# A change to a kernel

A Trainium2 kernel in Tile for eight cores. Each change is traced through the code before it is run; then its result is given, and at the end why.

## The inputs

From the reference program:

~~~python
D_MODEL = 1024
BATCH = 1
SEQ = 512
DEPTH = 2
DEC_BATCH = 1
DEC_SEQ = 1024
PAST_LEN = 128
HEAD_DIM = 64
A_HEADS = 8
A_KV_HEADS = 2
A_GROUP = A_HEADS // A_KV_HEADS
WINDOW = 128
BLOCK = 128
N_BUCKETS = 32
MAX_DIST = 128
B_HEADS = 4
B_NOPE = 64
B_ROPE = 32
B_V = 64
Q_RANK = 192
KV_RANK = 128
ROPE_THETA = 10000.0
Q_BLOCK = 128
C_HEADS = 4
GRID_W = 64
KH_MAX = 8
KW = 16
A_W = A_HEADS * HEAD_DIM
A_KV_W = A_KV_HEADS * HEAD_DIM
B_W = B_HEADS * B_V
C_W = C_HEADS * HEAD_DIM
MIX_W = A_W + B_W + C_W
IN_SIZES = (A_W, A_KV_W, A_KV_W, A_W,
            Q_RANK, KV_RANK, B_ROPE, B_W,
            C_W, C_W, C_W, C_W)
IN_W = sum(IN_SIZES)
DEEPNORM_ALPHA = (2 * DEPTH) ** 0.25
DEEPNORM_BETA = (8 * DEPTH) ** -0.25
LN_EPS = 1e-5
RMS_EPS = 1e-6
NEG = -1e30
kernel_name = 'hybrid_parallel_heads_encoder'
_drawn_inputs = setup_float32
def setup_float32(seed: int = 0) -> dict:
    key = jax.random.key(0)
    ks = jax.random.split(key, 20)
    f32 = jnp.float32
    nrm = lambda k, shape: jax.random.normal(k, shape, dtype=f32)
    col_scale = jnp.concatenate([
        jnp.full((n,), DEEPNORM_BETA if i in (2, 10) else 1.0, dtype=f32)
        for i, n in enumerate(IN_SIZES)])
    return {
        'x_prompt': nrm(ks[0], (BATCH, SEQ, D_MODEL)),
        'x_sample': nrm(ks[1], (DEC_BATCH, DEC_SEQ, D_MODEL)),
        'ln_in_g': 1.0 + 0.02 * nrm(ks[2], (D_MODEL,)),
        'ln_in_b': 0.02 * nrm(ks[3], (D_MODEL,)),
        't5_table': 0.1 * nrm(ks[4], (N_BUCKETS, A_HEADS)),
        'w_in': nrm(ks[5], (DEPTH, D_MODEL, IN_W)) * (D_MODEL ** -0.5) * col_scale,
        'w_uq': nrm(ks[6], (DEPTH, Q_RANK, B_HEADS * (B_NOPE + B_ROPE))) * (Q_RANK ** -0.5),
        'q_norm_g': 1.0 + 0.02 * nrm(ks[7], (DEPTH, Q_RANK)),
        'kv_norm_g': 1.0 + 0.02 * nrm(ks[8], (DEPTH, KV_RANK)),
        'w_uk': nrm(ks[9], (DEPTH, KV_RANK, B_HEADS * B_NOPE)) * (KV_RANK ** -0.5),
        'w_uv': nrm(ks[10], (DEPTH, KV_RANK, B_HEADS * B_V)) * (KV_RANK ** -0.5) * DEEPNORM_BETA,
        'sink': 0.5 * nrm(ks[11], (DEPTH, A_HEADS)),
        'rpb': 0.1 * nrm(ks[12], (DEPTH, C_HEADS, 2 * KH_MAX - 1, 2 * KW - 1)),
        'w_out': nrm(ks[13], (DEPTH, MIX_W, D_MODEL)) * (MIX_W ** -0.5) * DEEPNORM_BETA,
        'ln_g': 1.0 + 0.02 * nrm(ks[14], (DEPTH, D_MODEL)),
        'ln_b': 0.02 * nrm(ks[15], (DEPTH, D_MODEL)),
    }
def setup_float32(seed=0):
    import zlib
    import numpy as np
    out = dict(_drawn_inputs(seed))
    spreads = {}
    factors = {'ln_in_g': 2.79,
     'ln_in_b': 2.975,
     't5_table': 8.0,
     'w_uq': 7.892,
     'q_norm_g': 8.0,
     'kv_norm_g': 8.0,
     'w_uk': 8.0,
     'w_uv': 6.987,
     'sink': 64.0,
     'rpb': 8.0,
     'w_out': 3.045}
    for name, (base, spread) in spreads.items():
        noise = np.random.default_rng([zlib.crc32(name.encode()), seed]).standard_normal(out[name].shape)
        drawn = base * np.exp(spread * noise) if base else spread * noise
        out[name] = __import__('jax').numpy.asarray(drawn.astype(out[name].dtype))
    for name, factor in factors.items():
        out[name] = (out[name] * factor).astype(out[name].dtype)
    return out
def setup_inputs():
    return {k: jnp.asarray(v).astype(jnp.bfloat16) for k, v in setup_float32(0).items()}
~~~

## The kernel

This version passes the check below. Parts that the changes do not touch are left out, as marked.

~~~python
import math
import numpy as np
import concourse.bass as bass
from concourse import mybir
from concourse.libnrt import PhysicalAddress, get_dma_mask_from_physical, logical_to_physical_core_id
F32 = mybir.dt.float32
F16 = mybir.dt.float16
BF16 = mybir.dt.bfloat16
ALU = mybir.AluOpType
ACT = mybir.ActivationFunctionType
AX = mybir.AxisListType
NEG = -1e30
DEPTH = 2
ALPHA = (2 * DEPTH) ** 0.25
LN_EPS = 1e-5
RMS_EPS = 1e-6
SCALE_B = 96.0 ** -0.5
GROUPS = [list(range(8))]
TOK = (("s", 128, 0), ("p", 64, 128))
def input_shard_spec():
    ax = ("core_a", "core_b", "hbm")
    return {"x_prompt": (None, ax, None), "x_sample": (None, ax, None)}
def _bucket(rel):
    n = np.abs(rel)
    nf = np.maximum(n, 1).astype(np.float32)
    large = 8 + (np.log(nf / np.float32(8)) / np.float32(math.log(16.0)) * np.float32(8)).astype(np.int32)
    large = np.minimum(large, 15)
    return np.where(rel > 0, 16, 0) + np.where(n < 8, n, large)
def _consts():
    c = {}
# ... lines 31 to 51 left out
    for i in range(8):
        st = 2 * min(max(i - 2, 0), 3)
        for a in range(2):
            r = 2 * i + a
            r0 = min(max(r - 4, 0), 8)
            for j in range(10):
                rm[i, a, :, j, :] = out if r0 <= st + j < r0 + 8 else True
    c["maskC"] = rm.reshape(8, 128, 640)[:, ::-1] * np.float32(-NEG)
    mp = np.broadcast_to(out[None, ::-1, None, :], (2, 64, 8, 64)).reshape(128, 512)
    c["maskCp"] = mp * np.float32(-NEG)
    return c
def kernel(tc, ins, outs):
    import ml_dtypes
    nc = tc.nc
    cst = _consts()
    inl = lambda a, dt, n: nc.inline_tensor(np.ascontiguousarray(a.astype(dt)), name=n)
    bf = ml_dtypes.bfloat16
    d_t5oh = inl(cst["t5oh"], bf, "c_t5oh")
# ... lines 70 to 78 left out
    V, S, P, T = nc.vector, nc.scalar, nc.gpsimd, nc.tensor
    I32 = mybir.dt.int32
    RB = "R p f -> S p R f"
    with (
        tc.sbuf_pool(name="const", bufs=1) as cp,
        tc.sbuf_pool(name="small", bufs=2) as sp,
        tc.sbuf_pool(name="weights", bufs=1) as wpn,
        tc.sbuf_pool(name="work", bufs=1) as wp,
        tc.psum_pool(name="psS", bufs=2) as psS,
        tc.psum_pool(name="psM", bufs=2) as psM,
        tc.psum_pool(name="psT", bufs=2) as psT,
        tc.tile_pool(name="dram", bufs=1, space=bass.MemoryType.DRAM) as dp,
    ):
        def mm():
            return psM.tile([128, 512], F32, name="mm")
        def load(name, shape, dt, src, eng=nc.sync, pool=None, **kw):
            t = (pool or cp).tile(shape, dt, name=name, **kw)
            eng.dma_start(out=t[:], in_=src)
            return t
        xin = {}
        for n, m, _ in TOK:
            src = ins["x_sample" if n == "s" else "x_prompt"]
            xin[n] = load(f"xin_{n}", [m, 1024], BF16, src[0, :, :], pool=wp, tag={"s": "cvw", "p": "ckp"}[n])
        gb = wp.tile([54, 128], BF16, name="gb")
# ... lines 103 to 105 left out
        t5 = wp.tile([33, 8], BF16, name="t5")
# ... lines 107 to 119 left out
        def after(inst, dep):
            tc.add_manual_dep(inst.ins, dep.ins.name, mybir.DependencyInfo(mybir.DependencyClass.Sync, mybir.DependencyReason.DATA))
        chunks = {"kv": (512, 768), "ckv": (2144, 2656), "b": (1280, 1888), "q": (0, 512), "cq": (1888, 2144), "ag": (768, 1280), "cg": (2656, 2912)}
        def load_win(l, names, w, behind=None):
            wsrc = ins["w_in"][l, :, :].rearrange("(k p) c -> p k c", p=128)
            for nme in names:
                a, b = chunks[nme]
                t = wpn.tile([128, 8, b - a], BF16, name=f"w_{nme}")
                i = nc.sync.dma_start(out=t[:], in_=wsrc[:, :, a:b])
                if behind is not None:
                    after(i, behind)
                w[nme] = (t, a)
            return w
        def load_wout(l, behind):
            r = []
            for j, nme in enumerate(("q", "ag")):
                t = wpn.tile([128, 8, 512], BF16, name=f"w_{nme}")
                after(nc.sync.dma_start(out=t[:], in_=ins["w_out"][l, :, j * 512:(j + 1) * 512].rearrange("(k p) c -> p k c", p=128)), behind)
                r.append(t)
            return r
        win0 = load_win(0, ("b", "kv", "ckv"), {})
        rpn = wp.tile([24, 8, 64], BF16, name="rpn", tag="kw")
        V.memset(rpn[:], 0.0)
        nc.gpsimd.dma_start(out=rpn[4:19, :, 0:31], in_=ins["rpb"][:, :, :, :].rearrange("l h r c -> r (l h) c"))
        dC = dp.tile([8, 24, 64], BF16, name="dC")
        rope = load("rope", [128, 2, 192], F32, d_rope[bass.ds(pid, 1), :, :].rearrange("o p (z c) -> (o p) z c", z=2))
        wuqs = cp.tile([128, 2, 2, 384], BF16, name="wuq")
        nc.sync.dma_start(out=wuqs[:, 0, :, :], in_=ins["w_uq"][:, 0:128, :].rearrange("l p c -> p l c"))
        nc.sync.dma_start(out=wuqs[0:64, 1, :, :], in_=ins["w_uq"][:, 128:192, :].rearrange("l p c -> p l c"))
        wks = load("wuk", [128, 2, 256], BF16, ins["w_uk"][:, :, :].rearrange("l p c -> p l c"), nc.sync, wp)
        wuvs = load("wuv", [128, 2, 256], BF16, ins["w_uv"][:, :, :].rearrange("l p c -> p l c"), nc.sync)
        sk16 = load("sink", [128, 16], BF16, ins["sink"][:, :].rearrange("(o l) n -> o (l n)", o=1).to_broadcast([128, 16]), nc.sync)
        nc.sync.dma_start(out=dC[:, :, :].rearrange("a r c -> r a c"), in_=rpn[:])
        load_win(0, ("q", "cq"), win0)
        maskC_ = load("maskC", [128, 640], BF16, d_maskC[bass.ds(pid, 1), :, :].rearrange("o p c -> (o p) c"), pool=wp)
        maskC = maskC_[:]
        id32 = cp.tile([128, 128], F32, name="id32")
        V.tensor_copy(id32[:], idbf)
        id16 = cp.tile([128, 128], F16, name="id16")
        V.tensor_copy(id16[:], idbf)
        wuqr, wukd = [], []
        def permute_w(l):
            wr = cp.tile([128, 2, 2, 4, 32], BF16, name=f"wuqr{l}")
            for k, kk in ((0, 128), (1, 64)):
                wv_ = wuqs[0:kk, k, l, :].rearrange("p (h d) -> p h d", h=4)
                P.tensor_copy(wr[0:kk, k, 0, :, :], wv_[:, :, 64:96])
                P.tensor_copy(wr[0:kk, k, 1, :, 0:16], wv_[:, :, 80:96])
                P.tensor_copy(wr[0:kk, k, 1, :, 16:32], wv_[:, :, 64:80])
            wuqr.append(wr)
            wd = cp.tile([128, 4, 2, 64], BF16, name=f"wukd{l}")
            for e in range(2):
                P.tensor_copy(wd[:, :, e, :], wks[:, l, :].rearrange("p (h d) -> p h d", h=4))
            wukd.append(wd)
        ones = cp.tile([128, 128], F32, name="ones")
        v_ones = V.memset(ones[:], 1.0 / 1024)
        zero4 = cp.tile([128, 4], F32, name="zero4")
        V.memset(zero4[:], 0.0)
        ocol = {}
        for v in (192, 128):
            ocol[v] = cp.tile([128, 1], F32, name=f"ocol{v}")
            V.memset(ocol[v][:], 1.0 / v)
        def rsqrt(r, v, iv, av):
            c = 0.703952253
            V.tensor_single_scalar(iv, v.bitcast(I32), 1, op=ALU.logical_shift_right)
            V.tensor_scalar(r.bitcast(I32), iv, -1.0, float(0x5F1FFFF9), op0=ALU.mult, op1=ALU.add)
            for a, b, m in ((-c, 2.38924456 * c, 1), (-0.5, 1.5, 1)):
                V.tensor_tensor(av, r, r, op=ALU.mult)
                V.scalar_tensor_tensor(av, av, a, v, op0=ALU.mult, op1=ALU.mult)
                V.scalar_tensor_tensor(r, av, b, r, op0=ALU.add, op1=ALU.mult)
        def rsqrt_act(r, v):
            V.reciprocal(r, v)
            S.activation(r, r, ACT.Sqrt)
        def early_table(func, behind):
            d = sp.tile([128, 1], F32, name="dummy")
            after(S.activation(d[:], ones[:, 0:1], func), behind)
        def warm(n, dep):
            ps = mm()
            for i in range(n):
                after(T.matmul(ps[:, 0:128], idbf, pack[:, 0:128], start=True, stop=True), dep)
        def spread(ps_ap, colS, colP, p0):
            T.transpose(ps_ap[:, 0:128], colS.to_broadcast([128, 128]), id32[:])
            T.transpose(ps_ap[:, 128:192], colP[p0:p0 + 64, :].to_broadcast([64, 128]), id32[p0:p0 + 64, p0:p0 + 64])
        def colzero(ps):
            T.matmul(ps[:, 0:4], id32[:], zero4[:], start=True, stop=False)
        def colsum(ps, c, src, k, one, stop=False):
            T.matmul(ps[:, c:c + 1], src[0:k, 0:128], one[0:k, :], start=False, stop=False)
            T.matmul(ps[:, c + 1:c + 2], src[0:k, 64:192], one[0:k, :], start=False, stop=stop)
        gbT = cp.tile([128, 54], F32, name="gbT")
        x = cp.tile([128, 8, 192], F32, name="x")
        gcol = {-1: (0, 8), 0: (16, 32), 1: (24, 40)}
        xt = {}
        def new_x():
            xt["h"] = wp.tile([128, 8, 192], F16, name="xh")
            xt["l"] = wp.tile([128, 8, 192], F16, name="xl")
        def normalize(l, centred, R):
            g0, b0 = gcol[l]
            for j in range(4):
                t = wp.tile([128, 2, 192], F32, name="lnt", tag="tmp", bufs=3)
                V.tensor_tensor(t[:], centred(j, t), R[:, None, :].to_broadcast([128, 2, 192]), op=ALU.mult)
                for k in (2 * j, 2 * j + 1):
                    g, b = gbT[:, g0 + k:g0 + k + 1], gbT[:, b0 + k:b0 + k + 1]
                    S.activation(xt["h"][:, k, :], t[:, k % 2, :], ACT.Identity, scale=g, bias=b)
                    P.tensor_scalar(x[:, k, :], t[:, k % 2, :], g, b, op0=ALU.mult, op1=ALU.add)
            for j in range(4):
                sl = slice(2 * j, 2 * j + 2)
                V.tensor_tensor(xt["l"][:, sl, :], x[:, sl, :], xt["h"][:, sl, :], op=ALU.subtract)
        v5 = wp.tile([8, 1024], BF16, name="v5", tag="Q2")
        for i in range(2):
            ps = psM.tile([128, 512], F32, name="mm")
            T.matmul(ps[0:8, :], t5[:], t5oh[:, i * 512:(i + 1) * 512], start=True, stop=True)
            S.mul(v5[:, i * 512:(i + 1) * 512], ps[0:8, :], -1.0)
        d5 = dp.tile([8, 1024], BF16, name="d5")
        nc.sync.dma_start(out=d5[:, :], in_=v5[:])
        b5 = d5[:, :]
        early_table(ACT.Sqrt, v_ones)
        pts = psT.tile([128, 1024], BF16, name="tp")
        ptp = psT.tile([128, 1024], BF16, name="tp")
# ... lines 237 to 241 left out
        mv = sp.tile([128, 2, 2], F32, name="ln_mv")
        V.memset(mv[:], 1.0)
        for z, (n, m, _) in enumerate(TOK):
            st = sp.tile([128, 2, 6], F32, name="ln_st")
            for i in range(2):
                V.bn_stats(out=st[0:m, i, :], in_=xin[n][:, i * 512:(i + 1) * 512])
            V.bn_aggr(out=mv[0:m, z, :], in_=st[0:m, :, :].rearrange("p a b -> p (a b)"))
        V.tensor_copy(gbT[:, 0:16], ptp[:, 512:528])
        r4 = sp.tile([128, 2], F32, name="ln_r4")
        rv = sp.tile([128, 2], F32, name="ln_v2")
# ... lines 252 to 256 left out
        rn = wp.tile([128, 2, 192], F32, name="rn", tag="qrt")
        S.copy(rn[:], bc[:, 0:384].rearrange("p (z t) -> p z t", z=2))
        warm(28, v_add)
        new_x()
        def centred(j, t):
            for o, m, ps in ((0, 128, pts), (128, 64, ptp)):
                V.tensor_tensor(t[:, :, o:o + m], ps[:, 2 * j * m:(2 * j + 2) * m].rearrange("p (k t) -> p k t", k=2),
                                rn[:, 1:2, o:o + m].to_broadcast([128, 2, m]), op=ALU.subtract)
            return t[:]
        normalize(-1, centred, rn[:, 0, :])
        def late_consts():
            pt = psT.tile([128, 1024], BF16, name="tp")
            T.transpose(pt[:, 0:54], gb[:], idbf[0:54, 0:54])
            V.tensor_copy(gbT[:, 16:54], pt[:, 16:54])
            V.tensor_scalar_mul(gbT[:, 50:54], gbT[:, 50:54], SCALE_B)
        biasA = cp.tile([128, 8, 385], BF16, name="biasA")
        biasAp = cp.tile([128, 4, 321], BF16, name="biasAp")
        def skew(base, off, n_q, n_h, h_stride, n_k):
            return bass.AP(tensor=base.tensor, offset=base.offset + off, ap=[[1, n_q], [h_stride, n_h], [1, n_k]])
        bC = dC[:, :, :]
        def load_biasC(l):
            bc_ = cp.tile([128, 4, 640], BF16, name="biasC")
            bcp_ = cp.tile([128, 2, 512], BF16, name="biasCp")
            nc.sync.dma_start(out=bc_[:], in_=skew(bC, uP * 128 + (l * 6144 + 80), 128, 4, 1536, 640))
            for e in range(2):
                nc.sync.dma_start(out=bcp_[e * 64:(e + 1) * 64, :, :],
                                  in_=skew(bC, (11 - pid) * 64 + (l * 6144 + e * 1536 + 15 - 63), 64, 2, 3072, 512))
            return bc_, bcp_
        biasC, biasCp = load_biasC(0)
        load_win(0, ("cg", "ag"), win0)
        def masks_C(eng, behind=None):
            for b, m, n in ((biasC, maskC, 4), (biasCp, maskCp, 2)):
                for h in range(n):
                    i = eng.tensor_tensor(b[:, h, :], m, b[:, h, :], op=ALU.subtract)
                    if behind is not None:
                        after(i, behind)
        cnt = [0]
        def evac(out, in_):
            cnt[0] += 1
            (S.copy if cnt[0] % 3 else V.tensor_copy)(out, in_)
        for l in range(DEPTH):
            if l == 0:
                WD = win0
            else:
                WD = load_win(l, chunks, {}, qt_done)
            hp = l == 0
            xh, xl = xt["h"], xt["l"]
            def W(k, a, b):
                for t, c0 in WD.values():
                    if c0 <= a and b <= c0 + t.shape[2]:
                        return t[:, k, a - c0:b - c0]
                raise KeyError((a, b))
            permute_w(l)
            wb = WD["b"][0]
            wmix = wp.tile([128, 8, 128], BF16, name="wmix", tag="ckw")
            P.tensor_copy(wmix[:, :, 0:64], wb[:, :, 128:192])
            P.tensor_copy(wmix[:, :, 64:96], wb[:, :, 320:352])
            P.tensor_copy(wmix[:, :, 96:112], wb[:, :, 336:352])
            P.tensor_copy(wmix[:, :, 112:128], wb[:, :, 320:336])
            def projT(ps_ap, lhs_of_k, hl=False):
                for k in range(8):
                    i = T.matmul(ps_ap, lhs_of_k(k), xh[:, k, :], start=k == 0, stop=k == 7 and not hl)
                    if hl:
                        i = T.matmul(ps_ap, lhs_of_k(k), xl[:, k, :], start=False, stop=k == 7)
                return i
            snd1 = wp.tile([128, 960], F16, name="snd1")
            nv = 512 if hp else 256
            g1 = wp.tile([128, 8, 960], F16, name="g1")
            sndp = wp.tile([64, 384 + nv], F16, name="sndp")
            gp = wp.tile([128, 8, 384 + nv], F16, name="gp")
            snd2 = wp.tile([128, 1536 + nv], F16, name="snd2")
            g2 = wp.tile([128, 8, 1536 + nv], F16, name="g2")
            if l == 0:
                late_consts()
            pl = psS.tile([128, 1024], F32, name="S")
            pA, pB, pC = pl[:, 0:192], pl[:, 192:384], pl[:, 512:704]
            for i, xx in enumerate((xh, xl)):
                for k in range(8):
                    f, e = i == 0 and k == 0, i == 1 and k == 7
                    T.matmul(pC, W(k, 1472, 1600), xx[:, k, :], start=f, stop=e)
                    T.matmul(pA, W(k, 1280, 1408), xx[:, k, :], start=f, stop=False)
                    T.matmul(pB, wmix[:, k, :], xx[:, k, :], start=False, stop=e)
            sq = wp.tile([128, 3, 192], F32, name="sq3")
            cn = wp.tile([128, 3, 192], F32, name="cn", tag="og")
# ... lines 341 to 344 left out
            st = psT.tile([128, 512], F32, name="tp")
            colzero(st)
            colsum(st, 2, sq[:, 2, :], 128, ocol[128])
            colsum(st, 0, sq[:, 0, :], 128, ocol[192])
            colsum(st, 0, sq[:, 1, :], 64, ocol[192], True)
            vv = sp.tile([128, 4], F32, name="rms_v")
            V.tensor_scalar_add(vv[:], st[:, 0:4], RMS_EPS)
            rr = sp.tile([128, 4], F32, name="rms_r")
            ri = sp.tile([128, 4], I32, name="rs_i")
            ra = sp.tile([128, 4], F32, name="rs_a")
            X1 = snd2[:, 0:768].rearrange("p (h t) -> p h t", h=4)
            X2 = snd2[:, 768:1536].rearrange("p (h t) -> p h t", h=4)
            krt = wp.tile([128, 2, 192], F32, name="krt", tag="gtB")
            rsqrt(rr[:], vv[:], ri[:], ra[:])
            V.tensor_tensor(krt[64:96, 0, :], cn[64:96, 1, :], rope[64:96, 0, :], op=ALU.mult)
            V.tensor_tensor(krt[64:96, 1, :], cn[96:128, 1, :], rope[96:128, 1, :], op=ALU.mult)
            V.tensor_tensor(krt[64:96, 0, :], krt[64:96, 0, :], krt[64:96, 1, :], op=ALU.add)
            krb = krt[64:96, 0:1, :].to_broadcast([32, 4, 192])
            P.tensor_copy(X2[64:96, :, :], krb)
            kl1 = wp.tile([128, 192], F16, name="kl1", tag="qt")
            P.tensor_tensor(kl1[96:128, :], krt[64:96, 0, :], X2[64:96, 0, :], op=ALU.subtract)
            P.tensor_copy(X2[96:128, :, :], kl1[96:128, None, :].to_broadcast([32, 4, 192]))
            bc = psT.tile([128, 512], F32, name="tp")
            spread(bc[:, 192:384], rr[:, 2:3], rr[:, 3:4], 64)
            spread(bc[:, 0:192], rr[:, 0:1], rr[:, 1:2], 64)
            lc = lambda c: gbT[:, c + l:c + l + 1]
            ch = wp.tile([128, 3, 192], F16, name="ch")
            cl = wp.tile([128, 3, 192], F16, name="cl")
            V.scalar_tensor_tensor(cn[:, 2, :], cn[:, 2, :], lc(48), bc[:, 192:384], op0=ALU.mult, op1=ALU.mult)
            S.copy(ch[:, 2, :], cn[:, 2, :])
            V.tensor_tensor(cl[:, 2, :], cn[:, 2, :], ch[:, 2, :], op=ALU.subtract)
            V.scalar_tensor_tensor(cn[:, 0, :], cn[:, 0, :], lc(50), bc[:, 0:192], op0=ALU.mult, op1=ALU.mult)
            V.scalar_tensor_tensor(cn[0:64, 1, :], cn[0:64, 1, :], lc(52)[0:64, :], bc[0:64, 0:192], op0=ALU.mult, op1=ALU.mult)
            S.copy(ch[:, 0:2, :], cn[:, 0:2, :])
            V.tensor_tensor(cl[:, 0:2, :], cn[:, 0:2, :], ch[:, 0:2, :], op=ALU.subtract)
            ta = psS.tile([128, 2, 512], F32, name="S")
# ... lines 381 to 396 left out
            for h0 in (0, 2):
                ps = mm()
                for h in (h0, h0 + 1):
                    for j, c in enumerate((ch, cl)):
                        up = T.matmul(ps[:, (h - h0) * 192:(h - h0 + 1) * 192], wukd[l][:, h, :, :], c[:, 2, :], start=j == 0, stop=j == 1)
                if l == 0 and h0 == 0:
                    after(nc.sync.dma_start(out=biasA[:, :, 0:384], in_=skew(b5, uA * 128 + (256 - 127), 128, 8, 1024, 384)), up)
                    for e in range(2):
                        after(nc.sync.dma_start(out=biasAp[e * 64:(e + 1) * 64, :, 0:320], in_=skew(b5, uP * 64 + (256 - 63 + e * 1024), 64, 4, 2048, 320)), up)
                pv = ps[:, 0:384].rearrange("p (h t) -> p h t", h=2)
                S.copy(X1[:, h0:h0 + 2, :], pv)
                V.tensor_tensor(X2[0:64, h0:h0 + 2, :], pv[0:64], X1[0:64, h0:h0 + 2, :], op=ALU.subtract)
            for n, m, o in TOK:
                ps = mm()
                for j, c in enumerate((ch, cl)):
                    T.matmul(ps[0:m, 0:256], c[:, 2, o:o + m], wuvs[:, l, :], start=j == 0, stop=j == 1)
                dst = snd2[:, 1536:1536 + nv] if n == "s" else sndp[:, 384:384 + nv]
                S.copy(dst[:, 0:256], ps[0:m, 0:256])
                if hp:
# ... lines 416 to 421 left out
            def four(blocks):
                ps = psS.tile([128, 2, 512], F32, name="S")
                for i, (a, hl) in enumerate(blocks):
                    out = ps[:, i // 2, (i % 2) * 192:(i % 2) * 192 + 192]
                    projT(out, lambda k: W(k, a, a + 128), hl=hl)
                return ps[:, :, 0:384]
            aq = wp.tile([128, 4, 192], F16, name="aq")
            ps = psS.tile([128, 2, 512], F32, name="S")
# ... lines 430 to 437 left out
            gtA = wp.tile([128, 6, 192], F16, name="gtA")
            gtB = wp.tile([128, 2, 192], F32, name="gtB")
            def silu2(dst, ps, nz):
                th = wp.tile([128, 2, 384], F32, name="th", tag="sq3")
                S.activation(th[:, 0:nz, :], ps, ACT.Tanh, scale=0.5)
                V.scalar_tensor_tensor(dst, th[:, 0:nz, :], 1.0, ps, op0=ALU.add, op1=ALU.mult)
            cq = wp.tile([128, 2, 128], F16, name="cq")
            qbd = wp.tile([128, 2, 2, 64], F16, name="qbd")
# ... lines 446 to 452 left out
            Q1 = wp.tile([128, 4, 192], F16, name="Q1")
            Q2 = wp.tile([128, 4, 192], F16, name="Q2")
            kcs = [(0, 128, ch), (0, 128, cl), (1, 64, ch), (1, 64, cl)]
            ps = mm()
            for j in range(2):
                for i, (k, kk, c) in enumerate(kcs):
                    for e in range(2):
                        h = 2 * j + e
                        T.matmul(ps[e * 64:(e + 1) * 64, j * 192:(j + 1) * 192], wuqs[0:kk, k, l, h * 96:h * 96 + 64], c[0:kk, k, :], start=i == 0, stop=i == 3)
            pv = ps[:, 0:384].rearrange("p (j t) -> p j t", j=2)
            qt = wp.tile([128, 2, 192], F16, name="qt")
# ... lines 464 to 470 left out
            for z in range(2):
                for i, (k, kk, c) in enumerate(kcs):
                    T.matmul(ps[:, z * 192:(z + 1) * 192], wuqr[l][0:kk, k, z, :, :], c[0:kk, k, :], start=i == 0, stop=i == 3)
            qrt = wp.tile([128, 2, 192], F32, name="qrt")
            V.tensor_tensor(qrt[:], ps[:, 0:384].rearrange("p (z t) -> p z t", z=2), rope[:], op=ALU.mult)
            for h in range(4):
                sl = slice(32 * h, 32 * h + 32)
                V.tensor_tensor(Q2[64:96, h, :], qrt[sl, 0, :], qrt[sl, 1, :], op=ALU.add)
            P.tensor_copy(Q2[96:128, :, :], Q2[64:96, :, :])
            silu2(gtA[:, 0:4, :].rearrange("p (z b) t -> p z (b t)", z=2), four([(768 + 128 * i, False) for i in range(4)]), 2)
            silu2(gtB[:].rearrange("p b t -> p (b t)")[:, None, :], four([(1632, hp), (1760, hp)])[:, 0:1, :], 1)
            if l == 0:
                masks_C(V)
# ... lines 484 to 487 left out
            kw = wp.tile([128, 385], F16, name="kw")
            V.tensor_copy(kw[:, 0:384].rearrange("p (s t) -> p s t", s=3), g1[:, bass.ds(sA, 3), 0:128])
            V.memset(kw[:, 384:385], 0.0)
            vw = wp.tile([128, 3, 128], F16, name="vw")
            S.copy(vw[:], g1[:, bass.ds(sA, 3), 576:704])
            ckw = wp.tile([128, 2, 5, 128], F16, name="ckw")
            for b in range(2):
                S.copy(ckw[:, b, :, :], g1[:, bass.ds(sP, 5), 192 + b * 192:320 + b * 192])
            cvw = wp.tile([128, 5, 256], F16, name="cvw")
            P.tensor_copy(cvw[:], g1[:, bass.ds(sP, 5), 704:960])
            kwp = wp.tile([128, 321], F16, name="kwp")
            V.tensor_copy(kwp[:, 0:320].rearrange("p (s t) -> p s t", s=5), g1[:, bass.ds(sP, 5), 128:192])
            V.memset(kwp[:, 320:321], 0.0)
            ckp = wp.tile([128, 2, 8, 64], F16, name="ckp")
            for b in range(2):
                P.tensor_copy(ckp[:, b, :, :], g1[:, :, 192 + b * 192 + 128:192 + b * 192 + 192])
            vwp = wp.tile([128, 3, 128], F16, name="vwp", tag="qt")
            def move_p():
                for i in range(5):
                    V.tensor_copy(vwp[(i % 2) * 64:(i % 2) * 64 + 64, i // 2, :], gp[0:64, bass.ds(sP + i, 1), 0:128].rearrange("p o f -> p (o f)"))
                V.tensor_copy(gp[64:128, 0::2, 128:384 + nv], gp[0:64, 1::2, 128:384 + nv])
            og = wp.tile([128, 10, 192], F16, name="og")
            def prob(w):
                return wp.tile([128, 1024], F16, name="pr", bufs=3)
            turn = [0]
            def smax(ps_ap, bias_ap, nm, den, pr_ap, w):
                if bias_ap is not None:
                    turn[0] += 1
                    sc = wp.tile([128, 640], F32, name="sc", tag=("xh", "xl", "sq3")[turn[0] % 3])
                    V.tensor_tensor_reduce(out=sc[:, 0:w], in0=ps_ap, in1=bias_ap, scale=1.0, scalar=-NEG, op0=ALU.add, op1=ALU.min, accum_out=nm)
                    S.activation(pr_ap, sc[:, 0:w], ACT.Exp, bias=nm, scale=-1.0, accum_out=den)
                else:
                    V.tensor_reduce(out=nm, in_=ps_ap, axis=AX.X, op=ALU.max, negate=True)
                    S.activation(pr_ap, ps_ap, ACT.Exp, bias=nm, scale=1.0, accum_out=den)
            def scale_rows(a, den, eng=P):
                rd = sp.tile([128, 1], F32, name="rd", bufs=6)
                V.reciprocal(rd[:], den[:, 0:1])
                eng.tensor_scalar(a, a, rd[:], 0.5, op0=ALU.mult, op1=ALU.mult)
            def cols():
                return [sp.tile([128, 2], F32, name=k, bufs=6) for k in ("nm", "den")]
            def transposes(u, chunks_):
                pt = psT.tile([128, 1024], F16, name="tp")
                n = len(chunks_)
                for i, (a, b) in enumerate(chunks_):
                    T.transpose(pt[0:b - a, i * 128:(i + 1) * 128], u["pr"][:, a:b], id16[:])
                pT = wp.tile([128, 8, 128], F16, name="pT", bufs=3)
                full = [i for i, (a, b) in enumerate(chunks_) if b - a == 128]
                evac(pT[:, 0:len(full), :].rearrange("p c q -> p (c q)"), pt[:, 0:128 * len(full)])
                if len(full) < n:
                    evac(pT[0:64, n - 1, :], pt[0:64, 128 * (n - 1):128 * n])
                u["pT"] = pT
            acc = {}
            def done(po, c0, nb, sl):
                w = sl.stop - sl.start
                pv = po[:, 0:nb * w].rearrange("p (c t) -> p c t", c=nb)
                if c0 == 4:
                    t = wp.tile([128, 384], F32, name="tmp", bufs=3)
# ... lines 545 to 554 left out
            def a_unit(b):
                u = {}
                def s1():
                    u["ps"] = ps = psS.tile([128, 2, 512], F32, name="S")
                    for g in range(2):
                        T.matmul(ps[:, g, 0:385], aq[g * 64:(g + 1) * 64, b, sS], kw[g * 64:(g + 1) * 64, :], start=True, stop=True)
                def s2():
                    u["pr"] = pr = prob(0)
                    for g in range(2):
                        nm, den = cols()
                        smax(u["ps"][:, g, 0:385], biasA[:, g * 4 + b, :], nm[:, 0:1], den[:, 0:1], pr[:, g * 512:g * 512 + 385], 385)
                        scale_rows(pr[:, g * 512:g * 512 + 384], den)
                def s3():
                    transposes(u, [(g * 512 + i * 128, g * 512 + i * 128 + 128) for g in range(2) for i in range(3)])
# ... lines 569 to 583 left out
            def c_unit(h):
                u = {}
                e, b = h % 2, h // 2
                def s1():
                    u["ps"] = ps = psS.tile([128, 1024], F32, name="S")
                    q_ = cq[e * 64:e * 64 + 64, b, :]
                    T.matmul(ps[:, 0:512], q_, ckw[e * 64:e * 64 + 64, b, 0:4, :], start=True, stop=True)
                    T.matmul(ps[:, 512:640], q_, ckw[e * 64:e * 64 + 64, b, 4, :], start=True, stop=True)
                def s2():
                    nm, den = cols()
                    u["pr"] = pr = prob(0)
                    smax(u["ps"][:, 0:640], biasC[:, h, :], nm[:, 0:1], den[:, 0:1], pr[:, 0:640], 640)
                    scale_rows(pr[:, 0:640], den)
                def s3():
                    transposes(u, [(i * 128, i * 128 + 128) for i in range(5)])
# ... lines 599 to 612 left out
            def ap_unit(i_):
                u = {}
                g, t = i_ // 2, i_ % 2
                def s1():
                    u["ps"] = ps = psS.tile([128, 1024], F32, name="S")
                    for e in range(2):
                        T.matmul(ps[e * 64:(e + 1) * 64, 0:321], aq[g * 64:(g + 1) * 64, 2 * t + e, sQ], kwp[g * 64:(g + 1) * 64, :], start=True, stop=True)
                def s2():
                    nm, den = cols()
                    u["pr"] = pr = prob(0)
                    smax(u["ps"][:, 0:321], biasAp[:, i_, :], nm[:, 0:1], den[:, 0:1], pr[:, 0:321], 321)
                    scale_rows(pr[:, 0:320], den)
                def s3():
                    transposes(u, [(0, 128), (128, 256), (256, 320)])
                def s4():
                    if i_ == 0:
                        acc["Ap"] = mm()
                    po = acc["Ap"]
                    for i in range(3):
                        kk = 128 if i < 2 else 64
                        for e in range(2):
                            T.matmul(po[e * 64:(e + 1) * 64, i_ * 64:(i_ + 1) * 64], vwp[0:kk, i, g * 64:(g + 1) * 64],
                                     u["pT"][0:kk, i, e * 64:(e + 1) * 64], start=i == 0, stop=i == 2)
                    if i_ == 3:
                        done(po, 0, 4, sQ)
                return s1, s2, s3, s4
            def cp_unit(b):
                u = {}
                def s1():
                    u["ps"] = ps = psS.tile([128, 1024], F32, name="S")
                    T.matmul(ps[:, 0:512], qbd[:, b, :, :], ckp[:, b, :, :], start=True, stop=True)
                def s2():
                    nm, den = cols()
                    u["pr"] = pr = prob(0)
                    smax(u["ps"][:, 0:512], biasCp[:, b, :], nm[:, 0:1], den[:, 0:1], pr[:, 0:512], 512)
                    scale_rows(pr[:, 0:512], den)
                def s3():
                    transposes(u, [(i * 128, i * 128 + 128) for i in range(4)])
                def s4():
                    if b == 0:
                        acc["Cp"] = mm()
                    po = acc["Cp"]
                    for i in range(4):
                        for e in range(2):
                            h = 2 * b + e
                            T.matmul(po[e * 64:(e + 1) * 64, b * 64:(b + 1) * 64], gp[:, 2 * i, 128 + h * 64:192 + h * 64],
                                     u["pT"][:, i, e * 64:(e + 1) * 64], start=i == 0, stop=i == 3)
                    if b == 1:
                        done(po, 6, 2, sQ)
                return s1, s2, s3, s4
            nhl = 2 if hp else 1
            def b_unit(h):
                u = {}
                def s1():
                    u["ps"] = ps = psS.tile([128, 1024], F32, name="S")
                    for j, q_ in enumerate((Q1, Q2)):
                        for c in range(2):
                            T.matmul(ps[:, c * 512:(c + 1) * 512], q_[:, h, sS], g2[:, c * 4:c * 4 + 4, j * 768 + h * 192:j * 768 + h * 192 + 128], start=j == 0, stop=j == 1)
                def s2():
                    nm, den = cols()
                    u["pr"] = pr = prob(0)
                    smax(u["ps"][:], None, nm[:, 0:1], den[:, 0:1], pr[:], 1024)
                    scale_rows(pr[:], den, V)
                def s3():
                    transposes(u, [(i * 128, i * 128 + 128) for i in range(8)])
                def s4():
                    if h == 0:
                        acc["B"] = mm()
                    if h % 2 == 0:
                        acc["pT"] = u["pT"]
                        return
                    po = acc["B"]
                    for i in range(8):
                        for j in range(nhl):
                            for e, pT in enumerate((acc["pT"], u["pT"])):
                                hh = h - 1 + e
                                T.matmul(po[e * 64:(e + 1) * 64, (h // 2) * 128:(h // 2) * 128 + 128],
                                         g2[:, i, 1536 + j * 256 + hh * 64:1600 + j * 256 + hh * 64], pT[:, i, :],
                                         start=i == 0 and j == 0, stop=i == 7 and j == nhl - 1)
                    if h == 3:
                        done(po, 4, 2, sS)
                return s1, s2, s3, s4
            def bp_unit(t):
                u = {}
                def s1():
                    u["ps"] = ps = psS.tile([128, 1024], F32, name="S")
                    for j, q_ in enumerate((Q1, Q2)):
                        for e in range(2):
                            h = 2 * t + e
                            T.matmul(ps[e * 64:(e + 1) * 64, 0:512], q_[:, h, sQ], g2[:, :, j * 768 + h * 192 + 128:j * 768 + h * 192 + 192], start=j == 0, stop=j == 1)
                def s2():
                    nm, den = cols()
                    u["pr"] = pr = prob(0)
                    smax(u["ps"][:, 0:512], None, nm[:, 0:1], den[:, 0:1], pr[:, 0:512], 512)
                    scale_rows(pr[:, 0:512], den)
                def s3():
                    transposes(u, [(i * 128, i * 128 + 128) for i in range(4)])
                def s4():
                    if t == 0:
                        acc["Bp"] = mm()
                    po = acc["Bp"]
                    for i in range(4):
                        for j in range(nhl):
                            for e in range(2):
                                h = 2 * t + e
                                T.matmul(po[e * 64:(e + 1) * 64, t * 64:(t + 1) * 64], gp[:, 2 * i, 384 + j * 256 + h * 64:448 + j * 256 + h * 64],
                                         u["pT"][:, i, e * 64:(e + 1) * 64], start=i == 0 and j == 0, stop=i == 3 and j == nhl - 1)
                    if t == 1:
                        done(po, 4, 2, sQ)
                return s1, s2, s3, s4
            def run(units, fill={}):
                nu = len(units)
                for i in range(nu + 3):
                    if i < nu:
                        units[i][0]()
                    if 0 <= i - 2 < nu:
                        units[i - 2][2]()
                    if i < nu:
                        units[i][1]()
                    for f in fill.get(i, []):
                        f()
                    if 0 <= i - 3 < nu:
                        units[i - 3][3]()
            uA_, uC = [a_unit(b) for b in range(4)], [c_unit(h) for h in range(4)]
            uB, uBp = [b_unit(h) for h in range(4)], [bp_unit(t) for t in range(2)]
            uAp, uCp = [ap_unit(i) for i in range(4)], [cp_unit(b) for b in range(2)]
            sample = uB[0:2] + uC[0:2] + uB[2:4] + uC[2:4]
            prompt = uAp[0:2] + uBp[0:1] + uAp[2:4] + uBp[1:2] + uCp
            WO = load_wout(l, qt_done)
            if l == DEPTH - 1:
# ... lines 743 to 745 left out
                ida = wp.tile([128, 128], F32, name="ida", tag="wuk")
                V.tensor_scalar_mul(ida[:], id32[:], ALPHA)
                res = {}
                def project(n, m, o, tags):
                    st = sp.tile([128, 2, 6], F32, name="ln_st")
                    if n == "s":
                        pj = [psS.tile([128, 2, 512], F32, name="S")[:, 0, :] for j in range(2)]
                    else:
                        ps = psS.tile([128, 2, 512], F32, name="S")
                        pj = [ps[:, 0, :], ps[:, 1, :]]
                    for j in range(2):
                        for i in range(4):
                            T.matmul(pj[j][0:m, i * 128:(i + 1) * 128], x[:, j * 4 + i, o:o + m], ida[:], start=i == 0, stop=False)
                    for c0, c1 in ((0, 6), (6, 8)):
                        for j in range(2):
                            for c in range(c0, c1):
                                last = T.matmul(pj[j][0:m, :], og[:, c, o:o + m], WO[j][:, c, :], start=False, stop=c == 7)
                    for j in range(2):
                        V.bn_stats(out=st[0:m, j, :], in_=pj[j][0:m, :])
                    mv = sp.tile([128, 2], F32, name="ln_mv2")
                    V.bn_aggr(out=mv[0:m, :], in_=st[0:m, :, :].rearrange("p a b -> p (a b)"))
                    rr = sp.tile([128, 1], F32, name="ln_rr")
                    rv = sp.tile([128, 1], F32, name="ln_rv")
                    ri = sp.tile([128, 1], I32, name="ln_ri")
                    ra = sp.tile([128, 1], F32, name="ln_ra")
                    V.tensor_scalar_add(rv[0:m], mv[0:m, 1:2], LN_EPS)
                    if n == "s":
                        early_table(ACT.Sqrt, last)
                        rsqrt_act(rr[0:m], rv[0:m])
                    else:
                        rsqrt(rr[0:m], rv[0:m], ri[0:m], ra[0:m])
                    t = wpn.tile([m, 1024], F32, name="xtok", tag=tags[0])
                    out = wpn.tile([m, 1024], BF16, name="xo_" + n, tag=tags[1])
                    for j in range(2):
                        sl = slice(j * 512, (j + 1) * 512)
                        V.scalar_tensor_tensor(t[:, sl], pj[j][0:m, :], mv[0:m, 0:1], gl[0:m, sl], op0=ALU.subtract, op1=ALU.mult)
                        V.scalar_tensor_tensor(out[:, sl], t[:, sl], rr[0:m], bl[0:m, sl], op0=ALU.mult, op1=ALU.add)
                    res[n] = out
                def send(n, m, src, groups):
                    land = [pool.tile([m, q1 - q0 + 1, 1024], BF16, name=f"every_{n}{q0}", tag=tag) for q0, q1, pool, tag in groups]
                    out = outs[1 if n == "s" else 0][0, :, :].rearrange("(r p) f -> p r f", p=m)
                    parts = [slice(0, 512), slice(512, 1024)] if n == "s" else [slice(0, 1024)]
                    for h in parts:
                        nc.sync.dma_start(out=out[:, 0, h], in_=src[:, h], cond=pid == 0)
                    with tc.collective(replica_groups=GROUPS, shared_outs=[t[:] for t in land], sems=len(groups) * len(parts), stream="b" if n == "s" else None) as cc:
                        for arm in tc.SwitchCoreId([mybir.EngineType.Pool]):
                            rank = arm.logical % 8
                            phys = [logical_to_physical_core_id(arm.logical - rank + q, arm.node_id_4) for q in range(8)]
                            root = PhysicalAddress.from_phys(phys[0], node_id=arm.node_id_4)
                            masks = [get_dma_mask_from_physical(q, root.phys) for q in phys]
                            if rank == 0:
                                cc.wait_entry_barrier(synchronizes=[t[:] for t in land])
                            for sem, (h, (t, (q0, q1, _, _))) in zip(cc.sems, [(h, g) for h in parts for g in zip(land, groups)]):
                                if rank == 0:
                                    cc.wait_inc(sem, sum(k.bit_count() for k in masks[q0:q1 + 1]), acquire=[t[:, :, h]])
                                elif q0 <= rank <= q1:
                                    cc.remote_dma(t[:, rank - q0, h], src[:, h], remote_sem=sem, pid=root.pnc, routing_id=root.rid, dma_engine_mask=masks[rank])
                    for h in parts:
                        for t, (q0, q1, _, _) in zip(land, groups):
                            nc.sync.dma_start(out=out[:, q0:q1 + 1, h], in_=t[:, :, h], cond=pid == 0)
                run(uA_ + prompt + uB + uC, {4: [move_p], 15: [lambda: project("p", 64, 128, ("w_kv", "w_b"))]})
                send("p", 64, res["p"], ((1, 7, wp, "g1"),))
                project("s", 128, 0, ("w_ckv", "w_kv"))
                send("s", 128, res["s"], ((1, 2, wp, "snd2"), (4, 6, wp, "gp"), (3, 3, wp, "ckp"), (7, 7, wp, "Q2")))
                break
            run(uA_ + uAp + uC[0:2] + uB[0:2] + uC[2:4] + uB[2:4] + uBp + uCp, {5: [move_p]})
            if l == 0:
                biasC, biasCp = load_biasC(1)
            seq = [(0, 0), (1, 1), (2, 2), (3, 3), (4, 4), (5, 5), (8, 4), (9, 5), (6, 6), (7, 7)]
            sums = wp.tile([128, 384], F32, name="ln_s", tag="gtB")
            sqs = None
            for j in range(4):
                ps = mm()
                for i in range(2):
                    d = 2 * j + i
                    for q, (a, c) in enumerate(seq):
                        T.matmul(ps[:, i * 192:(i + 1) * 192], WO[d // 4][:, c, (d % 4) * 128:(d % 4) * 128 + 128], og[:, a, :], start=q == 0, stop=q == len(seq) - 1)
                xj = lambda j: x[:, 2 * j:2 * j + 2, :].rearrange("p c t -> p (c t)")
                yv = xj(j)
                y_ = V.scalar_tensor_tensor(yv, yv, ALPHA, ps[:, 0:384], op0=ALU.mult, op1=ALU.add)
                t = wp.tile([128, 384], F32, name="tmp", bufs=3)
                S.activation(t[:], yv, ACT.Square)
                if j == 0:
                    sqs = t
                    y_done = y_
                    early_table(ACT.Sqrt, y_)
                else:
                    V.tensor_tensor(sums[:], xj(0) if j == 1 else sums[:], yv, op=ALU.add)
                    V.tensor_tensor(sqs[:], sqs[:], t[:], op=ALU.add)
            st = psT.tile([128, 512], F32, name="tp")
            colzero(st)
            for c, a in ((0, sums), (2, sqs)):
                for i in range(2):
                    colsum(st, c, a[:, i * 192:(i + 1) * 192], 128, ones[:, 0:1], c == 2 and i == 1)
            mc = sp.tile([128, 2], F32, name="ln_mc")
            vc = sp.tile([128, 2], F32, name="ln_vc")
            rc = sp.tile([128, 2], F32, name="ln_rc")
            cp_mc = V.tensor_copy(mc[:], st[:, 0:2])
            V.tensor_tensor(vc[:], mc[:], mc[:], op=ALU.mult)
            V.scalar_tensor_tensor(vc[:], st[:, 2:4], LN_EPS, vc[:], op0=ALU.add, op1=ALU.subtract)
            rsqrt_act(rc[:], vc[:])
            bm = psT.tile([128, 512], F32, name="tp")
            spread(bm[:, 0:192], mc[:, 0:1], mc[:, 1:2], 64)
            br = mm()
            spread(br[:, 0:192], rc[:, 0:1], rc[:, 1:2], 64)
            mean = wp.tile([128, 192], F32, name="ln_mu", tag="gtA")
            S.copy(mean[:], bm[:, 0:192])
            for j in range(4):
                xv = x[:, 2 * j:2 * j + 2, :]
                (V if j < 2 else P).tensor_tensor(xv, xv, mean[:, None, :].to_broadcast([128, 2, 192]), op=ALU.subtract)
            warm(16, cp_mc)
            masks_C(P, y_done)
            new_x()
            normalize(l, lambda j, t: x[:, 2 * j:2 * j + 2, :], br[:, 0:192])
~~~

## The check

Each version is built for the chip and then run in the instruction-level simulator with its race detector on. The run must end, and the outputs must be finite and agree with the reference within bounds. A version can fail by a data race, a semaphore race, a deadlock, NaN or inf, wrong values, a read of memory that it has not written, or a refusal by the build. The simulator fills memory that was never written with NaN and refuses most reads of bytes that still belong to an earlier tile. Tile gives a tile its slot at its first write; tiles of one tag take their slots in the order in which the code first writes them, while other ready work may be reordered; a deadlock over slots is found when the kernel is built.

## Change 1, to the kernel above

~~~diff
--- before.py
+++ after.py
@@ -4,6 +4,7 @@
 from concourse import mybir
 from concourse.libnrt import PhysicalAddress, get_dma_mask_from_physical, logical_to_physical_core_id
 F32 = mybir.dt.float32
+F32R = mybir.dt.float32r
 F16 = mybir.dt.float16
 BF16 = mybir.dt.bfloat16
 ALU = mybir.AluOpType
@@ -158,17 +159,17 @@
         id16 = cp.tile([128, 128], F16, name="id16")
         V.tensor_copy(id16[:], idbf)
         wuqr, wukd = [], []
-        def permute_w(l):
+        def permute_w(l, dep):
             wr = cp.tile([128, 2, 2, 4, 32], BF16, name=f"wuqr{l}")
             for k, kk in ((0, 128), (1, 64)):
                 wv_ = wuqs[0:kk, k, l, :].rearrange("p (h d) -> p h d", h=4)
-                P.tensor_copy(wr[0:kk, k, 0, :, :], wv_[:, :, 64:96])
-                P.tensor_copy(wr[0:kk, k, 1, :, 0:16], wv_[:, :, 80:96])
-                P.tensor_copy(wr[0:kk, k, 1, :, 16:32], wv_[:, :, 64:80])
+                after(P.tensor_copy(wr[0:kk, k, 0, :, :], wv_[:, :, 64:96]), dep)
+                after(P.tensor_copy(wr[0:kk, k, 1, :, 0:16], wv_[:, :, 80:96]), dep)
+                after(P.tensor_copy(wr[0:kk, k, 1, :, 16:32], wv_[:, :, 64:80]), dep)
             wuqr.append(wr)
             wd = cp.tile([128, 4, 2, 64], BF16, name=f"wukd{l}")
             for e in range(2):
-                P.tensor_copy(wd[:, :, e, :], wks[:, l, :].rearrange("p (h d) -> p h d", h=4))
+                after(P.tensor_copy(wd[:, :, e, :], wks[:, l, :].rearrange("p (h d) -> p h d", h=4)), dep)
             wukd.append(wd)
         ones = cp.tile([128, 128], F32, name="ones")
         v_ones = V.memset(ones[:], 1.0 / 1024)
@@ -178,6 +179,8 @@
         for v in (192, 128):
             ocol[v] = cp.tile([128, 1], F32, name=f"ocol{v}")
             V.memset(ocol[v][:], 1.0 / v)
+        one_r = cp.tile([128, 1], F32R, name="one_r")
+        V.tensor_copy(one_r[:], ones[:, 0:1])
         def rsqrt(r, v, iv, av):
             c = 0.703952253
             V.tensor_single_scalar(iv, v.bitcast(I32), 1, op=ALU.logical_shift_right)
@@ -219,10 +222,11 @@
                 for k in (2 * j, 2 * j + 1):
                     g, b = gbT[:, g0 + k:g0 + k + 1], gbT[:, b0 + k:b0 + k + 1]
                     S.activation(xt["h"][:, k, :], t[:, k % 2, :], ACT.Identity, scale=g, bias=b)
-                    P.tensor_scalar(x[:, k, :], t[:, k % 2, :], g, b, op0=ALU.mult, op1=ALU.add)
+                    last = P.tensor_scalar(x[:, k, :], t[:, k % 2, :], g, b, op0=ALU.mult, op1=ALU.add)
             for j in range(4):
                 sl = slice(2 * j, 2 * j + 2)
                 V.tensor_tensor(xt["l"][:, sl, :], x[:, sl, :], xt["h"][:, sl, :], op=ALU.subtract)
+            return last
         v5 = wp.tile([8, 1024], BF16, name="v5", tag="Q2")
         for i in range(2):
             ps = psM.tile([128, 512], F32, name="mm")
@@ -263,7 +267,7 @@
                 V.tensor_tensor(t[:, :, o:o + m], ps[:, 2 * j * m:(2 * j + 2) * m].rearrange("p (k t) -> p k t", k=2),
                                 rn[:, 1:2, o:o + m].to_broadcast([128, 2, m]), op=ALU.subtract)
             return t[:]
-        normalize(-1, centred, rn[:, 0, :])
+        x_done = normalize(-1, centred, rn[:, 0, :])
         def late_consts():
             pt = psT.tile([128, 1024], BF16, name="tp")
             T.transpose(pt[:, 0:54], gb[:], idbf[0:54, 0:54])
@@ -306,13 +310,15 @@
                     if c0 <= a and b <= c0 + t.shape[2]:
                         return t[:, k, a - c0:b - c0]
                 raise KeyError((a, b))
-            permute_w(l)
+            if l == 0:
+                for z in range(DEPTH):
+                    permute_w(z, x_done)
             wb = WD["b"][0]
             wmix = wp.tile([128, 8, 128], BF16, name="wmix", tag="ckw")
-            P.tensor_copy(wmix[:, :, 0:64], wb[:, :, 128:192])
-            P.tensor_copy(wmix[:, :, 64:96], wb[:, :, 320:352])
-            P.tensor_copy(wmix[:, :, 96:112], wb[:, :, 336:352])
-            P.tensor_copy(wmix[:, :, 112:128], wb[:, :, 320:336])
+            (V if l == 0 else P).tensor_copy(wmix[:, :, 0:64], wb[:, :, 128:192])
+            (V if l == 0 else P).tensor_copy(wmix[:, :, 64:96], wb[:, :, 320:352])
+            (V if l == 0 else P).tensor_copy(wmix[:, :, 96:112], wb[:, :, 336:352])
+            (V if l == 0 else P).tensor_copy(wmix[:, :, 112:128], wb[:, :, 320:336])
             def projT(ps_ap, lhs_of_k, hl=False):
                 for k in range(8):
                     i = T.matmul(ps_ap, lhs_of_k(k), xh[:, k, :], start=k == 0, stop=k == 7 and not hl)
@@ -803,7 +809,7 @@
                     for h in parts:
                         for t, (q0, q1, _, _) in zip(land, groups):
                             nc.sync.dma_start(out=out[:, q0:q1 + 1, h], in_=t[:, :, h], cond=pid == 0)
-                run(uA_ + prompt + uB + uC, {4: [move_p], 15: [lambda: project("p", 64, 128, ("w_kv", "w_b"))]})
+                run(uA_ + prompt + uB + uC, {4: [move_p], 13: [lambda: project("p", 64, 128, ("w_kv", "w_b"))]})
                 send("p", 64, res["p"], ((1, 7, wp, "g1"),))
                 project("s", 128, 0, ("w_ckv", "w_kv"))
                 send("s", 128, res["s"], ((1, 2, wp, "snd2"), (4, 6, wp, "gp"), (3, 3, wp, "ckp"), (7, 7, wp, "Q2")))
@@ -812,7 +818,7 @@
             if l == 0:
                 biasC, biasCp = load_biasC(1)
             seq = [(0, 0), (1, 1), (2, 2), (3, 3), (4, 4), (5, 5), (8, 4), (9, 5), (6, 6), (7, 7)]
-            sums = wp.tile([128, 384], F32, name="ln_s", tag="gtB")
+            sums = wp.tile([128, 384], F32R, name="ln_s", tag="gtB")
             sqs = None
             for j in range(4):
                 ps = mm()
@@ -823,7 +829,7 @@
                 xj = lambda j: x[:, 2 * j:2 * j + 2, :].rearrange("p c t -> p (c t)")
                 yv = xj(j)
                 y_ = V.scalar_tensor_tensor(yv, yv, ALPHA, ps[:, 0:384], op0=ALU.mult, op1=ALU.add)
-                t = wp.tile([128, 384], F32, name="tmp", bufs=3)
+                t = wp.tile([128, 384], F32R, name="tmp", bufs=3)
                 S.activation(t[:], yv, ACT.Square)
                 if j == 0:
                     sqs = t
@@ -836,7 +842,7 @@
             colzero(st)
             for c, a in ((0, sums), (2, sqs)):
                 for i in range(2):
-                    colsum(st, c, a[:, i * 192:(i + 1) * 192], 128, ones[:, 0:1], c == 2 and i == 1)
+                    colsum(st, c, a[:, i * 192:(i + 1) * 192], 128, one_r[:], c == 2 and i == 1)
             mc = sp.tile([128, 2], F32, name="ln_mc")
             vc = sp.tile([128, 2], F32, name="ln_vc")
             rc = sp.tile([128, 2], F32, name="ln_rc")
~~~

### Trace

1. The hunks in order:
- New name `F32R`.
- `permute_w(l, dep)`: its GpSimd copies into `wuqr{l}` and `wukd{l}` gain a dependency on `dep`.
- New const tile `one_r`, [128,1] F32R, copied from `ones[:, 0:1]`.
- `normalize` returns its last GpSimd `tensor_scalar`, and `x_done` holds it.
- Both layers' `permute_w` calls run at l == 0. The `wmix` copies (tag `ckw`) go to VectorE at l == 0.
- The `project("p", ...)` fill moves from key 15 to key 13.
- `sums` (tag `gtB`) and the square tile `t` (tag `tmp`) become F32R, and the final `colsum` uses `one_r[:]`.

2. Does the added dependency close a cycle? `last = P.tensor_scalar(x[:, k, :], ...)` is assigned in the j, k loops, so after j = 3, k = 7 it is the write of x[:, 7, :]. It reads `gbT` and `t` only. No `wuqr` or `wukd` tile feeds `normalize(-1, ...)`, so the edge points from an earlier GpSimd instruction to later ones on that engine. It closes no loop.

3. Are the weights for l = 1 available when permuted at l = 0? `wuqs[:, 0, :, :]` and `wuqs[0:64, 1, :, :]` are loaded for both layers with "l p c -> p l c", and `wks` likewise. The k = 1 read stops at `kk` = 64, matching the loaded partitions. The tiles `wuqr0`, `wuqr1`, `wukd0`, `wukd1` have separate default tags in `cp`, and the lists are appended in order z = 0, 1. So `wukd[l]` and `wuqr[l]` name the same contents as before. `wks` reads now end earlier, before `ida` takes tag `wuk` in the last layer.

4. `wmix` on VectorE at l = 0: columns 0:64, 64:96, 96:112 and 112:128 cover all 128. Source and destination are SBUF BF16 at partition 0, with one input each, legal on either engine. The matmul `T.matmul(pB, wmix[:, k, :], ...)` takes its ordering from Tile's access tracking.

5. F32R operands. `sums` is 384 x 4 = 1536 B, the same as `gtB` (2 x 192 x 4), and the `tmp` slot size is unchanged. `one_r` adds one tiny tile. `one_r` is written by `V.tensor_copy` before any use.
`sums` is first written at j = 1 from `xj(0)`, then accumulated; `sqs` is the j = 0 square. Both `colsum` operands are F32R in the final call, while `colzero` keeps F32 operands into the same fp32 PSUM columns. The other `colsum` calls keep F32 `sq` and `ocol`.
Is a one-column F32R moving operand legal? The Trainium skill does not say. The operands agree in dtype and the output is fp32, so the printed lines show no fault here, but this stays a residual build risk.
Are 1.0/1024 and the statistics damaged? The constant is a power of two. How much the sums lose in F32R is not stated by the Trainium skill.

6. Does key 13 still come after everything `project("p")` reads? The run list is `uA_ + prompt + uB + uC`:
- 0-3: A units.
- 4, 5: Ap0, Ap1.
- 6: Bp0.
- 7, 8: Ap2, Ap3.
- 9: Bp1.
- 10, 11: Cp0, Cp1.
- 12-15: B units.
- 16-19: C units.

So nu = 20 and i runs from 0 to 22. Per trip the order is: s1 of unit i, s3 of unit i-2, s2 of unit i, the fill for i, then s4 of unit i-3.

7. First trips: i = 0 runs s1 and s2 of A0; i = 3 runs s4 of A0; i = 4 runs the `move_p` fill before s4 of A1. For the prompt outputs: s4 of Ap3 (unit 8) is at i = 11 and calls `done(po, 0, 4, sQ)`. s4 of Bp1 (unit 9) is at i = 12 and calls `done(po, 4, 2, sQ)`. s4 of Cp0 (unit 10) is at i = 13, and s4 of Cp1 (unit 11) is at i = 14. In `cp_unit`, only `if b == 1: done(po, 6, 2, sQ)` finishes the C heads, so chunks 6 and 7 for the prompt are finished at i = 14.

8. At i = 13 the trip is: s1 of B1, s3 of Cp1, s2 of B1, then the fill `project("p", 64, 128, ...)`, and only then s4 of Cp0. With key 15 the fill followed trip 14 and so followed the `done` call. With key 13 it precedes even the first C-head output matmul, and `done` one trip later.

9. What does the early `project` read? Its loop `for c0, c1 in ((0, 6), (6, 8))` issues `T.matmul(pj[j][0:m, :], og[:, c, o:o + m], WO[j][:, c, :], ...)` with o = 128, m = 64. At c = 6 and 7 it reads og[:, 6:8, 128:192]. Could another unit have written those columns? The sample C units are units 16-19 and come later. The prompt A and B units start at chunks 0 and 4 with 4 and 2 blocks. The body of `done` is partly left out, but its calls for c0 = 6 with sQ occur only in Cp1. No printed write fills those bytes before the read.

10. Could Tile move the read after the write? Tile orders by the accesses as traced. The matmul is traced before the `done` write, so that write becomes a write-after-read successor of the matmul. Reordering ready work cannot reverse that edge, and no manual dependency is given.

11. What lies in those bytes? `og` is [128, 10, 192] F16, 384 B per chunk, so chunk 6 starts at byte 2304 and chunk 7 ends at 3072. The slot is shared with `cn`, which is 3 x 192 x 4 = 2304 B. This layer's `cn` ends exactly where chunk 6 begins. The bytes still hold layer 0's `og`, an earlier tile of the tag. Data from an earlier tile is refused at most reads, this matmul's included, so a finite wrong product would come only after that refusal.

12. Remaining places for the move: the `psS` tile in `project` is requested after B1's tile, as it previously was after a later unit's tile, and it waits for B0's tile, whose s2 is already issued. The tags `w_kv` and `w_b` held projection weights already consumed. `send("p", ...)` still follows the whole run. These add no second fault.

13. Weighing: the `permute_w`, `wmix` and `sums` edits are covered by dependencies and matching sizes, with the F32R one-column matmul as the unproved build risk. The moved fill is certain on every schedule: og[:, 6:8, 128:192] is read at trip 13 and first written at trip 14. The forecast is a refused read of bytes of `og` that this tile has not written.

Verdict before the run: it reads memory that it has not written, or goes out of bounds (chance of passing: 4 in 100).

### Result

The version read memory that it had not written, or went out of bounds.

~~~text
concourse.bass_interp.WorkerFailure: Worker process crashed during simulation: 1 (exit code 1), 2 (exit code 1), 3 (exit code 1), 4 (exit code 1), 6 (exit code 1), 7 (exit code 1), 8 (exit code 1)
Worker 1 raised RuntimeError: Attempt to read data for sbuf tensor og_2102 (id: 289) accessed memory that's potentially conflicting with
- og_807 (line 515, id: 93)
(The other workers' errors are in this exception's `raised`, and on stderr.)
~~~

## Why change 1 failed

Another version passed the same check. Against the failing version (the hunks that bear on the fault; 9 others are left out):

~~~diff
--- before.py
+++ after.py
@@ -809,7 +803,7 @@
                     for h in parts:
                         for t, (q0, q1, _, _) in zip(land, groups):
                             nc.sync.dma_start(out=out[:, q0:q1 + 1, h], in_=t[:, :, h], cond=pid == 0)
-                run(uA_ + prompt + uB + uC, {4: [move_p], 13: [lambda: project("p", 64, 128, ("w_kv", "w_b"))]})
+                run(uA_ + uAp + uCp + uBp + uB + uC, {4: [move_p], 15: [lambda: project("p", 64, 128, ("w_kv", "w_b"))]})
                 send("p", 64, res["p"], ((1, 7, wp, "g1"),))
                 project("s", 128, 0, ("w_ckv", "w_kv"))
                 send("s", 128, res["s"], ((1, 2, wp, "snd2"), (4, 6, wp, "gp"), (3, 3, wp, "ckp"), (7, 7, wp, "Q2")))
~~~

The message reports a read of `og_2102` over bytes of `og_807`, an earlier tile. The message names no instruction, but the only printed reader of layer 1's `og` is `og[:, c, o:o + m]` in `project`, and for `project("p", 64, 128, ...)` at trip 13 the chunks whose `done` has not yet run are c = 6 and 7.

In `uA_ + prompt + uB + uC`, Cp0 and Cp1 are units 10 and 11. `units[i - 3][3]()` puts their s4 at trips 13 and 14, and `if b == 1: done(po, 6, 2, sQ)` runs only at trip 14. Key 13 runs `project` at trip 13, before either s4. The read is traced before its write, so Tile orders the write after the read. The layer-1 `cn` sharing the tag covers 3 x 192 x 4 = 2304 B and chunk 6 starts at 6 x 384 = 2304 B, so chunks 6 and 7 still hold layer 0's `og`.

The rule comes from the message and the stated check: most reads of bytes that still belong to an earlier tile are refused.

The repair's `15: [lambda: project(...)]` cures it. Its order has Cp1 at unit 9 (s4 at trip 12) and Bp1 at unit 11 (trip 14), both before trip 15. The passing kernel was protected by the same key. The reorder alone with key 13 would leave Bp1's `done` too late (not run).

A chip would be harmed: the code order makes those matmuls read layer 0's stale values.

The trace in hindsight. Steps 7 to 9 decided it: the trip count places `project` at 13 and Cp1's `done` at 14. Recounted: 20 units, trips 0 to 22, Cp1 as unit 11, s4 at 14. Step 11's sums hold (384 B per chunk, 2304 to 3072 B), and its forecast that layer 0's `og` fills those bytes matches `og_807`. 

Step 9 rests partly on the left-out body of `done`, and says so; the message supports it. The doubt in step 5 about a one-column F32R operand is settled for the build, since the simulation was reached. Whether F32R keeps the values within bounds stays open (not run). The trace named no second fault.

To carry over. When a fill is moved to an earlier trip of a software pipeline, recount the trip of the last stage of every unit whose output it reads, including the order of fill and s4 within one trip.
